# A change to a kernel

A Trainium2 kernel in raw Bass. Each change is traced through the code before it is run; then its result is given, and at the end why.

## The inputs

From the reference program:

~~~python
D_MODEL = 1024
BATCH = 1
SEQ = 512
DEPTH = 2
DEC_BATCH = 8
DEC_SEQ = 8
PAST_LEN = 2048
PAGE_SIZE = 128
N_MIXERS = 2
N_MLA_LAYERS = (DEPTH + 1) // 2
N_GLA_LAYERS = DEPTH // 2
D_FF = 2816
FFN_RESID = 0.5
EPS = 1e-6
MLA_HEADS = 8
MLA_Q_LORA = 384
MLA_KV_LORA = 256
MLA_NOPE = 128
MLA_ROPE = 64
MLA_V = 128
MLA_SCALE = (MLA_NOPE + MLA_ROPE) ** -0.5
ROPE_THETA = 10000.0
Q_BLOCK = 128
GLA_HEADS = 4
GLA_DK = D_MODEL // 2 // GLA_HEADS
GLA_DV = D_MODEL // GLA_HEADS
GLA_GATE_RANK = 16
GLA_GATE_NORM = 16.0
GLA_CHUNK = 64
kernel_name = 'hybrid_mla_gla_macaron_step'
_drawn_inputs = setup_inputs
def setup_inputs(seed: int = 0) -> dict:
    key = jax.random.key(seed)
    ks = jax.random.split(key, 24)
    n_pages = PAST_LEN // PAGE_SIZE
    n_pool = (DEC_BATCH * n_pages * 5) // 4
    def w(k, shape, fan_in):
        return jax.random.normal(k, shape, jnp.float32) * fan_in ** -0.5
    def gain(k, shape):
        return 1.0 + 0.02 * jax.random.normal(k, shape, jnp.float32)
    return {
        'x_prompt': jax.random.normal(ks[0], (BATCH, SEQ, D_MODEL), jnp.float32),
        'x_sample': jax.random.normal(ks[1], (DEC_BATCH, DEC_SEQ, D_MODEL), jnp.float32),
        'cache_ckv': jax.random.normal(ks[2], (N_MLA_LAYERS, n_pool, PAGE_SIZE, MLA_KV_LORA), jnp.float32),
        'cache_kpe': jax.random.normal(ks[3], (N_MLA_LAYERS, n_pool, PAGE_SIZE, MLA_ROPE), jnp.float32),
        'state_gla': 0.5 * jax.random.normal(ks[4], (N_GLA_LAYERS, DEC_BATCH, GLA_HEADS, GLA_DK, GLA_DV), jnp.float32),
        'page_table': jax.random.permutation(ks[5], n_pool)[:DEC_BATCH * n_pages].reshape(DEC_BATCH, n_pages).astype(jnp.int32),
        'norm_g': gain(ks[6], (DEPTH, 6, D_MODEL)),
        'ffn_w_in': w(ks[7], (DEPTH, 2, D_MODEL, 2 * D_FF), D_MODEL),
        'ffn_w_out': w(ks[8], (DEPTH, 2, D_FF, D_MODEL), D_FF),
        'mla_w_down': w(ks[9], (N_MLA_LAYERS, D_MODEL, MLA_Q_LORA + MLA_KV_LORA + MLA_ROPE), D_MODEL),
        'mla_g_q': gain(ks[10], (N_MLA_LAYERS, MLA_Q_LORA)),
        'mla_w_uq': w(ks[11], (N_MLA_LAYERS, MLA_Q_LORA, MLA_HEADS * (MLA_NOPE + MLA_ROPE)), MLA_Q_LORA),
        'mla_g_kv': gain(ks[12], (N_MLA_LAYERS, MLA_KV_LORA)),
        'mla_w_uk': w(ks[13], (N_MLA_LAYERS, MLA_KV_LORA, MLA_HEADS, MLA_NOPE), MLA_KV_LORA),
        'mla_w_uv': w(ks[14], (N_MLA_LAYERS, MLA_KV_LORA, MLA_HEADS, MLA_V), MLA_KV_LORA),
        'mla_w_o': w(ks[15], (N_MLA_LAYERS, MLA_HEADS * MLA_V, D_MODEL), MLA_HEADS * MLA_V),
        'gla_w_in': w(ks[16], (N_GLA_LAYERS, D_MODEL, 2 * GLA_HEADS * GLA_DK + 2 * GLA_HEADS * GLA_DV), D_MODEL),
        'gla_w_gk1': w(ks[17], (N_GLA_LAYERS, D_MODEL, GLA_GATE_RANK), D_MODEL),
        'gla_w_gk2': w(ks[18], (N_GLA_LAYERS, GLA_GATE_RANK, GLA_HEADS * GLA_DK), GLA_GATE_RANK),
        'gla_b_gk': 0.1 * jax.random.normal(ks[19], (N_GLA_LAYERS, GLA_HEADS * GLA_DK), jnp.float32),
        'gla_g_norm': gain(ks[20], (N_GLA_LAYERS, GLA_DV)),
        'gla_w_o': w(ks[21], (N_GLA_LAYERS, GLA_HEADS * GLA_DV, D_MODEL), GLA_HEADS * GLA_DV),
    }
def setup_inputs(seed=0):
    import zlib
    import numpy as np
    out = dict(_drawn_inputs(seed))
    spreads = {}
    factors = {'mla_g_q': 2.794, 'gla_g_norm': 5.458}
    for name, (base, spread) in spreads.items():
        noise = np.random.default_rng([zlib.crc32(name.encode()), seed]).standard_normal(out[name].shape)
        drawn = base * np.exp(spread * noise) if base else spread * noise
        out[name] = __import__('jax').numpy.asarray(drawn.astype(out[name].dtype))
    for name, factor in factors.items():
        out[name] = (out[name] * factor).astype(out[name].dtype)
    return out
~~~

## The kernel

This version passes the check below. Parts that the changes do not touch are left out, as marked.

~~~python
from contextlib import ExitStack
import numpy as np
import concourse.bass as bass
from concourse import mybir
F32 = mybir.dt.float32
F32R = mybir.dt.float32r
ALU = mybir.AluOpType
ACT = mybir.ActivationFunctionType
AX = mybir.AxisListType
P = 128
D_MODEL, SEQ, DEC_BATCH, DEC_SEQ = 1024, 512, 8, 8
D_FF = 2816
EPS = 1e-6
FFN_RESID = 0.5
DT = D_MODEL // P
FT = D_FF // P
TOK = SEQ + DEC_BATCH * DEC_SEQ
HALF = TOK // 2
SLOTS = 3
SLOT_W = 8 * P
OUT_SPLIT = (8, 7, 7)
RING = 6
HEADS, NOPE, ROPE, VD = 8, 128, 64, 128
Q_LORA, KV_LORA = 384, 256
QT, KT = Q_LORA // P, KV_LORA // P
# ... lines 26 to 31 left out
ATT = HEADS * QB
MLA_IN = QT + KT + 1
# ... lines 34 to 39 stand in the diff
SP_PAGES = 2
KEYS = 4 * PAGE
# ... lines 42 to 53 left out
def hybrid_step(nc, io, stages=STAGES):
    pre_gain = PRE_GAIN
    post_gain = [None] + POST_GAIN
    with ExitStack() as ctx:
        def sem(name):
            return ctx.enter_context(nc.semaphore(name))
        at = [(nc.sbuf_base + 63) // 64 * 64]
        def sb(name, shape, dt=F32, offset=None):
            if offset is None:
                offset = at[0]
                at[0] += (int(np.prod(shape[1:])) * 4 + 31) // 32 * 32
            return nc.alloc_sbuf_tensor_at(name, shape, dt, offset=offset)
        psum = ctx.enter_context(nc.psum_tensor("psum", [P, 8, 512], F32))
        bank = [psum[:, i, :] for i in range(8)]
        h = sb("h", [P, DT, TOK])
        x_at = at[0]
        x_hi = sb("x_hi", [P, DT, TOK], F32R)
        x_lo = sb("x_lo", [P, DT, TOK], F32R)
        g_at = at[0]
# ... lines 73 to 78 left out
        r_pre = sb("r_pre", [P, TOK])
        acc = sb("acc", [P, TOK])
        work_at = at[0]
        work = sb("work", [P, 4, HALF])
        sqp = sb("sqp", [P, 2, HALF])
# ... lines 84 to 87 left out
        eps_d, eps_q, eps_kv, one_c = (sb(n, [P, 1]) for n in ("eps_d", "eps_q", "eps_kv", "one_c"))
        tail_at = at[0]
# ... lines 90 to 95 stand in the diff
        kn = sb("kn", [P, HEADS, SEQ], offset=g_at + 16 * W4)
        v_at = g_at + 16 * W4 + HEADS * SEQ * 4
        cq_hi = sb("cq_hi", [P, QT, TOK], F32R, offset=v_at)
        cq_lo = sb("cq_lo", [P, QT, TOK], F32R, offset=v_at + QT * W4)
# ... lines 100 to 177 left out
        s_hi, s_lo = sem("s_hi"), sem("s_lo")
        s_used = sem("s_used")
        s_unit, s_evicted = sem("s_unit"), sem("s_evicted")
        s_silu, s_gu, s_guhi, s_gulo = sem("s_silu"), sem("s_gu"), sem("s_guhi"), sem("s_gulo")
        s_sq, s_acc = sem("s_sq"), sem("s_acc")
        s_stat, s_root = sem("s_stat"), sem("s_root")
# ... lines 184 to 190 stand in the diff
        s_cq, s_cqhi, s_cqlo = sem("s_cq"), sem("s_cqhi"), sem("s_cqlo")
        s_ckv, s_kvhi, s_kvlo = sem("s_ckv"), sem("s_kvhi"), sem("s_kvlo")
# ... lines 193 to 197 left out
        s_cache = [[sem(f"s_cache{i}_{g}") for g in range(GROUPS)] for i in range(SLOTS)]
        s_cache_p = [[sem(f"s_cache_p{i}_{g}") for g in range(GROUPS)] for i in range(SLOTS)]
# ... lines 200 to 202 left out
        g_const, g_gain = sem("g_const"), sem("g_gain")
# ... lines 204 to 215 left out
        H = [slice(0, HALF), slice(HALF, TOK)]
        FB, FO = 2 * FT, DT * len(OUT_SPLIT)
        n_st = len(stages)
        n_blocks = {"ffn": FB + FO, "mla": MLA_BLOCKS, "gla": GLA_BLOCKS}
        n_units = {"ffn": 4 * FT + 2 * DT, "mla": MLA_UNITS, "gla": GLA_UNITS}
        first_block = [sum(n_blocks[k] for k in stages[:i]) for i in range(n_st + 1)]
        first_unit = [sum(n_units[k] for k in stages[:i]) for i in range(n_st + 1)]
        ffn_no = [sum(k == "ffn" for k in stages[:i]) for i in range(n_st)]
# ... lines 224 to 242 stand in the diff
                g_plan += [("cum", hd, 0) for hd in range(GH + 1)]
            if j == 11:
                g_plan += [("kt", t, 0) for t in range(TT)]
            while j >= 12 and spread and (j + 1 - 12) * (GH * (LEVELS + 1)) > (GH * (LEVELS + 1) - len(spread)) * (GLA_IN - 12):
                kind, hd, lv = spread.pop(0)
                g_plan.append((kind, hd, lv))
                if lv >= 4:
# ... lines 250 to 263 stand in the diff
            if kind in ("lev", "levs") and lv < LEVELS:
# ... lines 265 to 290 left out
        def _(sp):
# ... lines 292 to 297 left out
            def ffn(st):
                b0, f = first_block[st], ffn_no[st]
# ... lines 300 to 378 left out
        def _(act):
            def split_hi(slot, landed, used=None):
                act.wait_ge(s_raw[slot], landed)
                if used is not None:
                    act.wait_ge(*used)
                act.activation(w_hi[slot][:, :], raw[slot][:, :], ACT.Copy).then_inc(s_hi, 1)
            def landed(n):
                return 16 * (n // SLOTS + 1)
            def root(count, dst, hf):
                act.wait_ge(s_stat, count)
                act.activation(dst, bank[6 + hf][:, 0:HALF], ACT.Sqrt, bias=eps_d[:, 0:1]).then_inc(s_root, 1)
            def chain(b, hf, ks=range(DT)):
                for k in ks:
                    c = 2 * DT * b + DT * hf + k
                    if b == 0:
                        act.wait_ge(s_h_in, 16 * (hf + 1))
                        act.wait_ge(s_gain, 2)
                    else:
                        act.wait_ge(s_hnew, c - 2 * DT + 1)
# ... lines 398 to 438 stand in the diff
                    used = (s_unit, v0 + 2 * m) if c == 0 else (s_used, 2 * DT * f + 2 * m + c)
                    split_hi(n % SLOTS, landed(n) + 16 * m, used)
                with act.Fori(0, DT - 1) as m:
# ... lines 442 to 447 left out
                square(y_ffn, m, 0, v0 + 2 * m + 1)
                root(stat_post[b] + 1, work[:, 2, :], 0)
                if b < n_st:
                    chain(b, 0, range(0, 4))
# ... lines 452 to 489 stand in the diff
                    act.wait_ge(s_evicted, u0 + pair_unit(j, 1) + 1)
                    act.activation(down_sq[:, j, :], down[:, j, :], ACT.Square).then_inc(s_dsq, 1)
                for j in range(2):
                    dst, eps = ((r_q, eps_q), (r_kv, eps_kv))[j]
                    for hf in range(2):
                        act.wait_ge(s_unit, u0 + M_SUM + 2 * j + hf + 1)
                        act.activation(dst[:, H[hf]], bank[(u0 + M_SUM + 2 * j + hf) % RING][:, 0:HALF], ACT.Sqrt,
                                       bias=eps[:, 0:1]).then_inc(s_mroot, 1)
                for j in range(QT):
                    act.wait_ge(s_cq, j + 1)
                    act.activation(cq_hi[:, j, :], down[:, j, :], ACT.Copy).then_inc(s_cqhi, 1)
                for j in range(KT):
                    act.wait_ge(s_ckv, j + 1)
                    act.activation(kv_hi[:, j, :], ckv[:, j, :], ACT.Copy).then_inc(s_kvhi, 1)
# ... lines 504 to 540 left out
                for bp in range(PAIRS):
# ... lines 542 to 554 left out
                    for f in (1, 3):
# ... lines 556 to 558 left out
                        act.activation(pt_s[:, 4 * f:4 * f + 4, :], bank[f].rearrange("p (g q) -> p g q", q=P),
                                       ACT.Copy).then_inc(s_fa, 1)
                act.wait_ge(s_so, 1)
                act.activation(x_hi[:, :, SEQ:TOK], bank[4].rearrange("p (h q) -> p h q", h=HEADS),
                               ACT.Copy).then_inc(s_ohi, 1)
                mix_out(st, n0 + MLA_BLOCKS - DT, u0 + M_O)
            def gla(st):
                n0, u0 = first_block[st], first_unit[st]
                def split_n(j):
                    split_hi((n0 + j) % SLOTS, landed(n0 + j), (s_unit, u0 + gla_used[j - 3]))
                def level_exp(i):
                    if i < N_X:
                        hd, lv = x_of(i)
# ... lines 572 to 579 stand in the diff
                        split_n(a + 2)
# ... lines 581 to 612 left out
                for m in range(DT):
# ... lines 614 to 616 left out
                    act.activation(o_sq[:, m, :], o_t[:, m, :], ACT.Square).then_inc(g_osq, 1)
                for hd in range(GH):
                    for hf in range(2):
                        u = u0 + G_SUM + 2 * hd + hf
                        act.wait_ge(s_unit, u + 1)
                        act.activation(o_r[:, hd, H[hf]], bank[u % RING][:, 0:HALF], ACT.Sqrt,
                                       bias=eps_v[:, 0:1]).then_inc(g_root, 1)
                for m in range(DT):
                    act.wait_ge(g_og, m + 1)
                    act.activation(x_hi[:, m, :], o_t[:, m, :], ACT.Copy).then_inc(g_ohi, 1)
                mix_out(st, n0 + GLA_IN, u0 + G_O)
            split_hi(0, 16)
# ... lines 629 to 635 stand in the diff
        def _(pool):
            def split_lo(slot, n1):
                pool.wait_ge(s_hi, n1)
                pool.tensor_tensor(w_lo[slot][:, :], raw[slot][:, :], w_hi[slot][:, :].bitcast(F32),
# ... lines 640 to 656 stand in the diff
                with pool.Fori(0, (FT - 1) // 3) as i:
                    for j in range(6):
                        n = b0 + 4 + j
                        split_lo(n % SLOTS, n + 1 + 6 * i)
                n0 = b0 + FB
                with pool.Fori(0, DT - 1) as m:
                    for c in range(3):
                        split_lo((n0 + c + 2) % SLOTS, n0 + c + 3 + 3 * m)
# ... lines 665 to 686 stand in the diff
                    low(n0 + j)
                load_pages(pool, first_unit[st], s_cache_p, SP_PAGES, 4)
                mix_out(st, n0 + MLA_BLOCKS - DT)
            def gla(st):
                n0 = first_block[st]
                def k_mul(i):
                    if i < N_X:
                        hd, lv = x_of(i)
                        pool.wait_ge(g_exp, i + 1)
# ... lines 696 to 701 stand in the diff
                        low(n0 + a + 2)
# ... lines 703 to 705 left out
                    if kind == "lev":
# ... lines 707 to 709 left out
                        if c > 0:
# ... lines 711 to 713 left out
                            pool.tensor_tensor(att_p[:, a, :], att_p[:, a, :], masked[:, n_a % 2, :], ALU.add).then_inc(g_att, 1)
                            n_a += 1
                    if kind == "levs" and c > 4:
# ... lines 717 to 719 left out
                        pool.tensor_tensor(att_s[:, a, :], att_s[:, a, :], masked_s[:, n_s % 2, :], ALU.add).then_inc(g_att_s, 1)
# ... lines 721 to 726 left out
                    last.then_inc(g_own, 1)
# ... lines 728 to 736 stand in the diff
        def _(dve):
# ... lines 738 to 749 left out
            def x_low(b, hf, k):
                dve.wait_ge(s_xhi, 2 * DT * b + DT * hf + k + 1)
                gk = pre_gain[b] * DT + k
# ... lines 753 to 758 stand in the diff
                dve.reciprocal(rst, rst).then_inc(s_rst, 1)
                dve.wait_ge(s_rst, 2 * (b - 1) + hf + 1)
                for k in range(DT + 2):
                    if k < DT:
                        gk = post_gain[b] * DT + k
                        dve.scalar_tensor_tensor(out=y[:, k, H[hf]], in0=y[:, k, H[hf]], scalar=gain_s[:, gk:gk + 1],
                                                 in1=rst, op0=ALU.mult, op1=ALU.mult).then_inc(s_yn, 1)
                    if 1 <= k <= DT:
                        dve.wait_ge(s_yn, 2 * DT * (b - 1) + DT * hf + k)
                        dve.tensor_tensor(h[:, k - 1, H[hf]], h[:, k - 1, H[hf]], y[:, k - 1, H[hf]],
                                          ALU.add).then_inc(s_hnew, 1)
                    if k >= 2 and b < n_st:
                        x_low(b, hf, k - 2)
            def evict(u, dst, hf, bk, r=P):
                dve.wait_ge(s_unit, u + 1)
                dve.tensor_tensor(dst, bank[bk][0:r, 0:HALF], r_pre[0:r, H[hf]], ALU.mult).then_inc(s_evicted, 1)
            def r_ready(b, hf):
                dve.wait_ge(s_root, stat_pre[b] + hf + 1)
                dve.reciprocal(r_pre[:, H[hf]], r_pre[:, H[hf]]).then_inc(s_rpre, 1)
                dve.wait_ge(s_rpre, 2 * b + hf + 1)
            def out_unit(st, y, m, hf, u, bk, sq_n, acc_n):
                dve.wait_ge(s_unit, u + 1)
                dve.tensor_copy(y[:, m, H[hf]], bank[bk][:, 0:HALF]).then_inc(s_evicted, 1)
                dve.wait_ge(s_sq, sq_n)
                if acc_n is None:
                    dve.tensor_copy(acc[:, H[hf]], work[:, hf, :]).then_inc(s_acc, 1)
# ... lines 785 to 790 stand in the diff
                dve.tensor_tensor(work[:, 2 + hf, :], work[:, hf, :], work[:, 2 + hf, :], ALU.mult).then_inc(s_gu, 1)
            def gate_low(q, hf, pi):
                dve.wait_ge(s_guhi, q + 1)
                dve.tensor_tensor(gu_lo[:, pi, H[hf]], work[:, 2 + hf, :], gu_hi[:, pi, H[hf]].bitcast(F32),
                                  ALU.subtract).then_inc(s_gulo, 1)
            def ffn(st):
                u0, f = first_unit[st], ffn_no[st]
# ... lines 798 to 821 stand in the diff
                with dve.Fori(0, 2) as i:
                    for m in range(1, 4):
# ... lines 824 to 855 stand in the diff
                dve.wait_ge(s_mla_c, 48)
                dve.wait_ge(s_evicted, u0 + 2 * MLA_IN)
                t_k = [work[0:ROPE, 2 * i:2 * i + 2, :].rearrange("p a b -> p (a b)") for i in range(2)]
                dve.tensor_tensor(t_k[0], down[0:ROPE, MLA_IN - 1, :], rope_tab[0:ROPE, :], ALU.mult).then_inc(s_rt, 1)
                dve.tensor_tensor(t_k[1], down[ROPE:P, MLA_IN - 1, :], rope_tab[ROPE:P, :], ALU.mult).then_inc(s_rt, 1)
# ... lines 861 to 863 left out
                dve.tensor_tensor(kpe[:, :], t_k[0], t_k[1], ALU.add).then_inc(s_kpe, 1)
# ... lines 865 to 1008 left out
            def gla(st):
# ... lines 1010 to 1014 left out
                def in_evict(j, hf, u):
                    bk = bank[u % RING]
# ... lines 1017 to 1027 left out
                def level_dif(i):
                    if i < N_X:
                        hd, lv = x_of(i)
                        x1, x2, _ = halves(xl[i % 3], lv)
                        g1, g2, ref = halves(cum[:, hd, :], lv)
                        if i >= 3:
                            dve.wait_ge(s_unit, u0 + lev_unit[i - 3] + 1)
                        dve.tensor_tensor(x1, ref, g1, ALU.subtract).then_inc(g_dif, 1)
                        dve.tensor_tensor(x2, g2, ref, ALU.subtract).then_inc(g_dif, 1)
                def q_mul(i):
                    if i < N_X:
                        hd, lv = x_of(i)
                        dve.wait_ge(g_exp, i + 1)
# ... lines 1041 to 1051 stand in the diff
                for (kind, a, c), un in zip(g_plan, g_unit):
                    u = u0 + un
                    bk = bank[u % RING]
# ... lines 1055 to 1057 left out
                    if kind in ("gate", "cum", "kt", "lev", "levs", "vt"):
                        dve.wait_ge(s_unit, u + 1)
                    if kind == "gate":
# ... lines 1061 to 1063 left out
                        dve.tensor_copy(zc[0:r, a % 2, :], bk[0:r, :]).then_inc(s_evicted, 1)
# ... lines 1065 to 1175 left out
                    dve.wait_ge(g_store[i], 32 if i + SS < DEC_BATCH else 16)
                mix_out(st, u0 + G_O)
# ... lines 1178 to 1183 stand in the diff
        def _(pe):
            def three(out, w, x, start, stop):
                (wh, wl), (xh, xl) = w, x
                pe.matmul(out, wh, xh, start=start, stop=False)
                pe.matmul(out, wh, xl, start=False, stop=False)
                return pe.matmul(out, wl, xh, start=False, stop=stop)
            def weights(slot, c0, n=P):
                return w_hi[slot][:, c0:c0 + n], w_lo[slot][:, c0:c0 + n]
            def free(u):
                if not (isinstance(u, int) and u < RING):
# ... lines 1194 to 1232 stand in the diff
                    k0 = sum(OUT_SPLIT[:c])
                    for k in range(OUT_SPLIT[c]):
                        last = three(bank[bk][:, 0:HALF], weights(slot, k * P),
# ... lines 1236 to 1238 left out
                def out_tile(m, more):
                    for c in range(3):
                        n = n0 + 3 * m + c
                        pe.wait_ge(s_lo, n + 1 + 3 * more)
# ... lines 1243 to 1256 left out
                for hf in range(2):
                    free(v1 + hf)
                    for c in range(3):
                        if hf == 0:
                            pe.wait_ge(s_lo, n1 + c + 1)
                        last = out_part(c, hf, (n1 + c) % SLOTS, (v1 + hf) % RING)
                        if hf == 1:
                            if c < 2:
                                last.then_inc(s_used, 1)
                            if c == 0:
                                pe.wait_ge(s_acc, 2 * DT * (st + 1) - 1)
                                pe.wait_ge(s_rpre, 2 * st + 2)
# ... lines 1269 to 1300 stand in the diff
                        free(u)
                        x_unit(u % RING, (n0 + j) % SLOTS, hf).then_inc(s_unit, 1)
                for lo, hi in ((0, QT), (QT, QT + KT)):
                    pe.wait_ge(s_dsq, hi)
                    for hf in range(2):
# ... lines 1306 to 1310 left out
                        last.then_inc(s_unit, 1)
# ... lines 1312 to 1476 left out
                pe.wait_ge(s_olo, HEADS + 1)
# ... lines 1478 to 1484 stand in the diff
                    bk = bank[u % RING]
                    if kind == "in":
                        pe.wait_ge(s_lo, n0 + a + 1)
                        for hf in range(2):
                            free(u + hf)
                            x_unit((u + hf) % RING, (n0 + a) % SLOTS, hf).then_inc(s_unit, 1)
                        continue
                    free(u)
                    if kind == "gate":
                        r = rows_of(a)
                        pe.wait_ge(g_const, 64)
                        pe.wait_ge(g_gain, 2)
                        last = pe.matmul(bk[0:r, :], z_t[0:GATE_ONE + 1, a * P:a * P + r], gk2[:, :], start=True, stop=True)
                    elif kind == "cum":
                        pe.wait_ge(g_gate, 2 * TT)
                        for i in range(QB if a < GH else GH):
                            if a < GH:
                                last = pe.matmul(bk[:, i * P:(i + 1) * P], gate[:, i, a * DK:(a + 1) * DK], tri[:, 0:P],
# ... lines 1503 to 1592 left out
def rotary_tables():
    half = ROPE // 2
# ... lines 1595 to 1685 left out
~~~

## The check

Each version is built for the chip and then run in the instruction-level simulator with its race detector on. The run must end, and the outputs must be finite and agree with the reference within bounds. A version can fail by a data race, a semaphore race, a deadlock, NaN or inf, wrong values, a read of memory that it has not written, or a refusal by the build. The simulator fills memory that was never written with NaN and refuses most reads of bytes that still belong to an earlier tile.

## Change 1, to the kernel above

~~~diff
--- before.py
+++ after.py
@@ -34,6 +34,8 @@
 MLA_BLOCKS = MLA_IN + HEADS + 2 + 2 + DT
 MLA_UNITS = 2 * MLA_IN + 4 + 4 * HEADS + HEADS + 2 * QB + KT + 2 * DT
 LOOK = 4
+HEAD = 3
+TAIL = DT - 3
 S_BANK = (0, 1, 6, 7)
 PAIRS = DEC_BATCH // 2
 GROUPS = PAGES // 4
@@ -90,6 +92,7 @@
         y_ffn = sb("y_ffn", [P, DT, TOK], offset=x_at + DT * TOK * 4)
         y_mix = sb("y_mix", [P, DT, TOK], offset=g_at)
         W4 = TOK * 4
+        sq8 = sb("sq8", [P, DT, TOK], offset=g_at + DT * W4)
         qn = sb("qn", [P, HEADS, TOK], offset=g_at)
         qpe = sb("qpe", [ROPE, HEADS, TOK], offset=g_at + 8 * W4)
         down = sb("down", [P, MLA_IN, TOK], offset=g_at + 16 * W4)
@@ -184,7 +187,7 @@
         s_rst, s_rpre = sem("s_rst"), sem("s_rpre")
         s_yn, s_hnew = sem("s_yn"), sem("s_hnew")
         s_xhi, s_xlo = sem("s_xhi"), sem("s_xlo")
-        s_hsq, s_hacc = sem("s_hsq"), sem("s_hacc")
+        s_hsq, s_hacc, s_tree = sem("s_hsq"), sem("s_hacc"), sem("s_tree")
         s_out = sem("s_out")
         s_mla_c, s_ukt, s_uvf = sem("s_mla_c"), sem("s_ukt"), sem("s_uvf")
         s_dsq, s_mroot, s_mg = sem("s_dsq"), sem("s_mroot"), sem("s_mg")
@@ -224,19 +227,20 @@
         stat_pre = [4 * b for b in range(n_st + 1)]
         stat_post = [None] + [4 * b - 2 for b in range(1, n_st + 1)]
         def pair_unit(j, hf):
-            return 2 * hf + j if j < 2 else 2 * j + hf
+            return HEAD * hf + j if j < HEAD else 2 * j + hf
         M_SUM = 2 * MLA_IN
         M_Q = M_SUM + 4
         M_K = M_Q + 4 * HEADS
         M_V = M_K + HEADS
         M_L = M_V + 2 * QB
         M_O = M_L + KT
-        mla_used = ([3, 4] + [2 * j + 2 for j in range(2, MLA_IN)] + [M_Q + 4 * i + 4 for i in range(HEADS)]
+        mla_used = ([4, 5, 6] + [2 * j + 2 for j in range(HEAD, MLA_IN)] + [M_Q + 4 * i + 4 for i in range(HEADS)]
                     + [M_K + 4, M_K + 8] + [M_V + 4, M_V + 8])
         g_plan = []
         spread = [("lev", hd, lv) for hd in range(GH) for lv in range(LEVELS + 1)]
         for j in range(2, GLA_IN):
-            g_plan.append(("in", j, 0))
+            if j >= HEAD:
+                g_plan.append(("in", j, 0))
             if j == 2:
                 g_plan += [("gate", t, 0) for t in range(TT)]
             if j == 5:
@@ -250,14 +254,14 @@
                     g_plan.append(("levs", hd, lv))
         g_plan += [("vt", t, c) for t in range(TT) for c in range(2)]
         assert not spread
-        g_unit, u = [], 4
+        g_unit, u = [], 2 * HEAD
         for kind, _, _ in g_plan:
             g_unit.append(u)
             u += 2 if kind == "in" else 1
         G_SUM = u
         G_O = G_SUM + 2 * GH
         assert G_O + 2 * DT == GLA_UNITS, (G_O + 2 * DT, GLA_UNITS)
-        gla_used = [3, 4] + [u + 2 for (kind, _, _), u in zip(g_plan, g_unit) if kind == "in"]
+        gla_used = [4, 5, 6] + [u + 2 for (kind, _, _), u in zip(g_plan, g_unit) if kind == "in"]
         N_X = GH * LEVELS
         lev_unit = [0] * N_X
         for (kind, hd, lv), un in zip(g_plan, g_unit):
@@ -398,41 +402,60 @@
                     gk = pre_gain[b] * DT + k
                     act.activation(x_hi[:, k, H[hf]], h[:, k, H[hf]], ACT.Identity,
                                    scale=gain_s[:, gk:gk + 1]).then_inc(s_xhi, 1)
-                    if c >= 2:
-                        act.wait_ge(s_hacc, c - 1)
-                    act.activation(sqp[:, c % 2, :], h[:, k, H[hf]], ACT.Square).then_inc(s_hsq, 1)
-            def roots_pre(st):
-                root(stat_pre[st] + 1, r_pre[:, H[0]], 0)
-                root(stat_pre[st] + 2, r_pre[:, H[1]], 1)
+                    act.activation(sq8[:, k, H[hf]], h[:, k, H[hf]], ACT.Square).then_inc(s_hsq, 1)
+            def root_pre(st, hf):
+                root(stat_pre[st] + hf + 1, r_pre[:, H[hf]], hf)
+            def second_half(b):
+                chain(b, 1, range(0, 4))
+                root_pre(b, 0)
+                chain(b, 1, range(4, 8))
             def silu(u, hf):
                 act.wait_ge(s_evicted, u + 1)
                 act.activation(work[:, hf, :], work[:, hf, :], ACT.Silu).then_inc(s_silu, 1)
             def gate_hi(n, i, hf):
                 act.wait_ge(s_gu, n + 1)
                 act.activation(gu_hi[:, i, H[hf]], work[:, 2 + hf, :], ACT.Copy).then_inc(s_guhi, 1)
-            def square(y, m, hf, ev, acc_n=None):
+            def square(y, m, hf, ev):
                 act.wait_ge(s_evicted, ev)
-                if acc_n is not None:
-                    act.wait_ge(s_acc, acc_n)
+                act.activation(work[:, hf, :], y[:, m, H[hf]], ACT.Square).then_inc(s_sq, 1)
+            def evict_square(y, m, hf, u, before):
+                act.wait_ge(s_unit, u + 1)
+                act.wait_ge(s_evicted, u)
+                act.activation(y[:, m, H[hf]], bank[u % RING][:, 0:HALF], ACT.Copy).then_inc(s_evicted, 1)
+                act.wait_ge(s_acc, before)
+                act.wait_ge(s_evicted, u + 1)
                 act.activation(work[:, hf, :], y[:, m, H[hf]], ACT.Square).then_inc(s_sq, 1)
             def ffn(st):
                 b0, u0, f = first_block[st], first_unit[st], ffn_no[st]
                 q0 = 2 * FT * f
-                roots_pre(st)
+                def split_n(j, used):
+                    n = b0 + j
+                    split_hi(n % SLOTS, landed(n), (s_unit, u0 + used))
                 silu(u0, 0)
+                root_pre(st, 1)
                 gate_hi(q0, 0, 0)
-                split_hi((b0 + 3) % SLOTS, landed(b0 + 3), (s_unit, u0 + 3))
-                silu(u0 + 2, 1)
+                split_n(3, 4)
+                split_n(4, 5)
+                split_n(5, 6)
+                silu(u0 + 3, 1)
                 gate_hi(q0 + 1, 0, 1)
-                with act.Fori(0, (FT - 1) // 3) as i:
-                    for p in range(1, 4):
-                        n = b0 + 2 * p + 2
-                        split_hi(n % SLOTS, landed(n) + 32 * i, (s_unit, u0 + 4 * p + 12 * i))
-                        for hf in range(2):
-                            silu(u0 + 4 * p + hf + 12 * i, hf)
-                        split_hi((n + 1) % SLOTS, landed(n + 1) + 32 * i, (s_unit, u0 + 4 * p + 2 + 12 * i))
-                        for hf in range(2):
-                            gate_hi(q0 + 2 * p + hf + 6 * i, p + 3 * i, hf)
+                for hf in range(2):
+                    silu(u0 + 2 + 3 * hf, hf)
+                for hf in range(2):
+                    gate_hi(q0 + 2 + hf, 1, hf)
+                def pair(p, i):
+                    n = b0 + 2 * p + 2
+                    split_hi(n % SLOTS, landed(n) + 32 * i, (s_unit, u0 + 4 * p + 12 * i))
+                    for hf in range(2):
+                        silu(u0 + 4 * p + hf + 12 * i, hf)
+                    split_hi((n + 1) % SLOTS, landed(n + 1) + 32 * i, (s_unit, u0 + 4 * p + 2 + 12 * i))
+                    for hf in range(2):
+                        gate_hi(q0 + 2 * p + hf + 6 * i, p + 3 * i, hf)
+                pair(2, 0)
+                pair(3, 0)
+                with act.Fori(0, (FT - 4) // 3) as i:
+                    for p in range(4, 7):
+                        pair(p, i)
                 n0, v0 = b0 + FB, u0 + 4 * FT
                 def split_out(m, c):
                     n = n0 + c + 2
@@ -452,38 +475,40 @@
                     split_out(m, 1)
                     chain(b, 0, range(4, 8))
                     split_out(m, 2)
-                square(y_ffn, m, 1, v0 + 2 * m + 2)
+                evict_square(y_ffn, m, 1, v0 + 2 * m + 1, 2 * DT * st + 2 * m)
                 root(stat_post[b] + 2, work[:, 3, :], 1)
                 if b < n_st:
                     n = first_block[b] + 2
                     split_hi(n % SLOTS, landed(n), (s_unit, first_unit[b]))
-                    chain(b, 1)
+                    second_half(b)
             def mix_out(st, n0, v0):
-                with act.Fori(0, 2) as i:
-                    for m in range(3):
-                        n = n0 + m + 2
-                        split_hi(n % SLOTS, landed(n) + 16 * i, (s_unit, v0 + 2 * m + 6 * i))
-                        for hf in range(2):
-                            square(y_mix, m + 3 * i, hf, v0 + 2 * m + hf + 1 + 6 * i)
-                a0, b = 2 * DT * st, st + 1
-                n = n0 + DT
-                split_hi(n % SLOTS, landed(n), (s_unit, v0 + 12))
-                square(y_mix, 6, 0, v0 + 13)
-                square(y_mix, 7, 0, v0 + 14, a0 + 13)
+                a0, b, t0 = 2 * DT * st, st + 1, v0 + 2 * TAIL
+                def split_n(j, used):
+                    n = n0 + j
+                    split_hi(n % SLOTS, landed(n), (s_unit, used))
+                for m in range(TAIL):
+                    split_n(m + 2, v0 + 2 * m)
+                    for hf in range(2):
+                        square(y_mix, m, hf, v0 + 2 * m + hf + 1)
+                split_n(TAIL + 2, t0)
+                for j in range(3):
+                    square(y_mix, TAIL + j, 0, t0 + j + 1)
                 root(stat_post[b] + 1, work[:, 2, :], 0)
                 chain(b, 0, range(0, 4))
-                split_hi((n + 1) % SLOTS, landed(n + 1), (s_unit, v0 + 15))
+                split_n(DT, t0 + 4)
+                evict_square(y_mix, TAIL, 1, t0 + 3, a0 + 2 * TAIL)
                 chain(b, 0, range(4, 8))
-                square(y_mix, 6, 1, v0 + 15)
-                square(y_mix, 7, 1, v0 + 16, a0 + 15)
+                split_n(DT + 1, t0 + 5)
+                for j in range(1, 3):
+                    evict_square(y_mix, TAIL + j, 1, t0 + 3 + j, a0 + 2 * TAIL + 3 + j)
+                split_n(DT + 2, t0 + 6)
                 root(stat_post[b] + 2, work[:, 3, :], 1)
-                split_hi((n + 2) % SLOTS, landed(n + 2), (s_unit, v0 + 16))
-                chain(b, 1)
+                second_half(b)
             def mla(st):
                 n0, u0 = first_block[st], first_unit[st]
                 def split_n(j):
                     split_hi((n0 + j) % SLOTS, landed(n0 + j), (s_unit, u0 + mla_used[j - 3]))
-                roots_pre(st)
+                root_pre(st, 1)
                 for j in range(3, MLA_IN + 3):
                     split_n(j)
                 for j in range(QT + KT):
@@ -572,8 +597,9 @@
                         n = TOK if lv >= 4 else SEQ
                         act.wait_ge(g_dif, 2 * (i + 1))
                         act.activation(xl[i % 3][:, 0:n], xl[i % 3][:, 0:n], ACT.Exp).then_inc(g_exp, 1)
-                roots_pre(st)
+                root_pre(st, 1)
                 split_n(3)
+                split_n(4)
                 xi = 0
                 for (kind, a, c), u in zip(g_plan, g_unit):
                     if kind == "in" and a + 2 < GLA_IN + 2:
@@ -629,7 +655,7 @@
             split_hi(1, 16)
             chain(0, 0)
             split_hi(2, 16)
-            chain(0, 1)
+            second_half(0)
             for st, kind in enumerate(stages):
                 {"ffn": ffn, "mla": mla, "gla": gla}[kind](st)
         @blk.gpsimd
@@ -640,17 +666,6 @@
                                    ALU.subtract).then_inc(s_lo, 1)
             def low(n):
                 split_lo(n % SLOTS, n + 1)
-            def hacc(b, hf, ks=range(DT)):
-                for k in ks:
-                    c = 2 * DT * b + DT * hf + k
-                    pool.wait_ge(s_hsq, c + 1)
-                    if k == 0:
-                        if b > 0:
-                            pool.wait_ge(s_rst, 2 * (b - 1) + hf + 1)
-                        pool.tensor_copy(acc[:, H[hf]], sqp[:, c % 2, :]).then_inc(s_hacc, 1)
-                    else:
-                        pool.wait_ge(s_hacc, c)
-                        pool.tensor_tensor(acc[:, H[hf]], acc[:, H[hf]], sqp[:, c % 2, :], ALU.add).then_inc(s_hacc, 1)
             def ffn(st):
                 b0 = first_block[st]
                 low(b0 + 3)
@@ -665,22 +680,16 @@
                 n1 = n0 + 3 * (DT - 1)
                 low(n1 + 2)
                 if st + 1 < n_st:
-                    hacc(st + 1, 0, range(0, 4))
                     low(n1 + 3)
-                    hacc(st + 1, 0, range(4, 8))
                     low(n1 + 4)
                     low(n1 + 5)
-                    hacc(st + 1, 1)
             def mix_out(st, n0):
                 with pool.Fori(0, 2) as i:
                     for m in range(3):
                         split_lo((n0 + m + 2) % SLOTS, n0 + m + 3 + 3 * i)
                 low(n0 + DT)
-                hacc(st + 1, 0, range(0, 4))
                 low(n0 + DT + 1)
-                hacc(st + 1, 0, range(4, 8))
                 low(n0 + DT + 2)
-                hacc(st + 1, 1)
             def mla(st):
                 n0 = first_block[st]
                 for j in range(3, MLA_BLOCKS - DT + 2):
@@ -696,6 +705,7 @@
                         first = halves(xl[i % 3], lv)[0]
                         pool.tensor_tensor(first, first, halves(qk[:, GH + hd, :], lv)[0], ALU.mult).then_inc(g_xk, 1)
                 low(n0 + 3)
+                low(n0 + 4)
                 xi = n_a = n_s = 0
                 for (kind, a, c), u in zip(g_plan, g_unit):
                     if kind == "in":
@@ -728,9 +738,7 @@
                 mix_out(st, n0 + GLA_IN)
             low(0)
             low(1)
-            hacc(0, 0)
             low(2)
-            hacc(0, 1)
             for st, kind in enumerate(stages):
                 {"ffn": ffn, "mla": mla, "gla": gla}[kind](st)
         @blk.vector
@@ -753,6 +761,14 @@
                 dve.scalar_tensor_tensor(out=x_lo[:, k, H[hf]], in0=h[:, k, H[hf]], scalar=gain_s[:, gk:gk + 1],
                                          in1=x_hi[:, k, H[hf]].bitcast(F32), op0=ALU.mult,
                                          op1=ALU.subtract).then_inc(s_xlo, 1)
+            def tree(b, hf):
+                dve.wait_ge(s_hsq, 2 * DT * b + DT * (hf + 1))
+                t = 2 * (2 * b + hf)
+                for i, n in enumerate((4, 2)):
+                    dve.tensor_tensor(sq8[:, 0:n, H[hf]], sq8[:, 0:n, H[hf]], sq8[:, n:2 * n, H[hf]],
+                                      ALU.add).then_inc(s_tree, 1)
+                    dve.wait_ge(s_tree, t + i + 1)
+                dve.tensor_tensor(acc[:, H[hf]], sq8[:, 0, H[hf]], sq8[:, 1, H[hf]], ALU.add).then_inc(s_hacc, 1)
             def post(b, hf, y):
                 rst = work[:, 2 + hf, :]
                 dve.wait_ge(s_root, stat_post[b] + hf + 1)
@@ -785,6 +801,10 @@
                 else:
                     dve.wait_ge(s_acc, acc_n)
                     dve.tensor_tensor(acc[:, H[hf]], acc[:, H[hf]], work[:, hf, :], ALU.add).then_inc(s_acc, 1)
+            def acc_unit(hf, sq_n, acc_n):
+                dve.wait_ge(s_sq, sq_n)
+                dve.wait_ge(s_acc, acc_n)
+                dve.tensor_tensor(acc[:, H[hf]], acc[:, H[hf]], work[:, hf, :], ALU.add).then_inc(s_acc, 1)
             def gate_up(q, hf, ev):
                 dve.wait_ge(s_silu, q + 1)
                 dve.wait_ge(s_evicted, ev)
@@ -798,24 +818,40 @@
                 q0 = 2 * FT * f
                 for hf in range(2):
                     r_ready(st, hf)
-                    evict(u0 + 2 * hf, work[:, hf, :], hf, (u0 + 2 * hf) % RING)
-                    evict(u0 + 2 * hf + 1, work[:, 2 + hf, :], hf, (u0 + 2 * hf + 1) % RING)
-                    gate_up(q0 + hf, hf, u0 + 2 * hf + 2)
+                    u = u0 + HEAD * hf
+                    evict(u, work[:, hf, :], hf, u % RING)
+                    evict(u + 1, work[:, 2 + hf, :], hf, (u + 1) % RING)
+                    if hf == 0:
+                        tree(st, 1)
+                    gate_up(q0 + hf, hf, u + 2)
+                    dve.wait_ge(s_gu, q0 + hf + 1)
+                    evict(u + 2, work[:, hf, :], hf, (u + 2) % RING)
                 for hf in range(2):
                     gate_low(q0 + hf, hf, 0)
-                with dve.Fori(0, (FT - 1) // 3) as i:
-                    for p in range(1, 4):
-                        u = u0 + 4 * p
-                        q = q0 + 2 * p
-                        for hf in range(2):
-                            evict(u + hf + 12 * i, work[:, hf, :], hf, (u + hf) % RING)
-                        for hf in range(2):
-                            dve.wait_ge(s_gulo, q + hf - 1 + 6 * i)
-                            evict(u + 2 + hf + 12 * i, work[:, 2 + hf, :], hf, (u + 2 + hf) % RING)
-                            gate_up(q + hf + 6 * i, hf, u + 3 + hf + 12 * i)
-                            if hf == 1:
-                                gate_low(q + 6 * i, 0, p + 3 * i)
-                        gate_low(q + 1 + 6 * i, 1, p + 3 * i)
+                for hf in range(2):
+                    u = u0 + 2 * HEAD + hf
+                    dve.wait_ge(s_gulo, q0 + hf + 1)
+                    evict(u, work[:, 2 + hf, :], hf, u % RING)
+                    gate_up(q0 + 2 + hf, hf, u + 1)
+                for hf in range(2):
+                    gate_low(q0 + 2 + hf, hf, 1)
+                def pair(p, i):
+                    u = u0 + 4 * p
+                    q = q0 + 2 * p
+                    for hf in range(2):
+                        evict(u + hf + 12 * i, work[:, hf, :], hf, (u + hf) % RING)
+                    for hf in range(2):
+                        dve.wait_ge(s_gulo, q + hf - 1 + 6 * i)
+                        evict(u + 2 + hf + 12 * i, work[:, 2 + hf, :], hf, (u + 2 + hf) % RING)
+                        gate_up(q + hf + 6 * i, hf, u + 3 + hf + 12 * i)
+                        if hf == 1:
+                            gate_low(q + 6 * i, 0, p + 3 * i)
+                    gate_low(q + 1 + 6 * i, 1, p + 3 * i)
+                pair(2, 0)
+                pair(3, 0)
+                with dve.Fori(0, (FT - 4) // 3) as i:
+                    for p in range(4, 7):
+                        pair(p, i)
                 v0, a0 = u0 + 4 * FT, 2 * DT * st
                 for hf in range(2):
                     out_unit(st, y_ffn, 0, hf, v0 + hf, (v0 + hf) % RING, a0 + hf + 1, None)
@@ -824,32 +860,40 @@
                         for hf in range(2):
                             n = 2 * m + hf + 6 * i
                             out_unit(st, y_ffn, m + 3 * i, hf, v0 + n, (v0 + 2 * m + hf) % RING, a0 + n + 1, a0 + n - 1)
-                for hf in range(2):
-                    n = 2 * DT - 2 + hf
-                    out_unit(st, y_ffn, DT - 1, hf, v0 + n, (v0 + n) % RING, a0 + n + 1, a0 + n - 1)
-                    post(st + 1, hf, y_ffn)
+                n = 2 * DT - 2
+                out_unit(st, y_ffn, DT - 1, 0, v0 + n, (v0 + n) % RING, a0 + n + 1, a0 + n - 1)
+                post(st + 1, 0, y_ffn)
+                acc_unit(1, a0 + n + 2, a0 + n + 1)
+                if st + 1 < n_st:
+                    tree(st + 1, 0)
+                post(st + 1, 1, y_ffn)
             def mix_out(st, v0):
                 a0 = 2 * DT * st
                 for hf in range(2):
                     out_unit(st, y_mix, 0, hf, v0 + hf, (v0 + hf) % RING, a0 + hf + 1, None)
-                for m in range(1, 6):
+                for m in range(1, TAIL):
                     for hf in range(2):
                         n = 2 * m + hf
                         out_unit(st, y_mix, m, hf, v0 + n, (v0 + n) % RING, a0 + n + 1, a0 + n - 1)
-                for hf in range(2):
-                    for j in range(2):
-                        n = 12 + 2 * hf + j
-                        before = a0 + n if j else a0 + 11 + hf
-                        out_unit(st, y_mix, 6 + j, hf, v0 + n, (v0 + n) % RING, a0 + n + 1, before)
-                    post(st + 1, hf, y_mix)
+                for j in range(3):
+                    n = 2 * TAIL + j
+                    out_unit(st, y_mix, TAIL + j, 0, v0 + n, (v0 + n) % RING, a0 + n + 1, a0 + n)
+                post(st + 1, 0, y_mix)
+                for j in range(3):
+                    n = 2 * TAIL + 3 + j
+                    acc_unit(1, a0 + n + 1, a0 + n)
+                tree(st + 1, 0)
+                post(st + 1, 1, y_mix)
             def mla(st):
                 u0 = first_unit[st]
                 for hf in range(2):
+                    if hf == 1:
+                        tree(st, 1)
                     r_ready(st, hf)
-                    for j in range(2):
+                    for j in range(HEAD):
                         u = u0 + pair_unit(j, hf)
                         evict(u, down[:, j, H[hf]], hf, u % RING)
-                for j in range(2, MLA_IN):
+                for j in range(HEAD, MLA_IN):
                     for hf in range(2):
                         u = u0 + pair_unit(j, hf)
                         evict(u, down[:, j, H[hf]], hf, u % RING)
@@ -1041,11 +1085,12 @@
                         second = halves(xl[i % 3], lv)[1]
                         dve.tensor_tensor(second, second, halves(qk[:, hd, :], lv)[1], ALU.mult).then_inc(g_xq, 1)
                 for hf in range(2):
+                    if hf == 1:
+                        tree(st, 1)
                     r_ready(st, hf)
                     if hf == 0:
-                        dve.wait_ge(s_hacc, 2 * DT * (st + 1))
                         dve.memset(z_t[GATE_ONE:GATE_ONE + 1, :], 1.0).then_inc(g_gain, 1)
-                    for j in range(2):
+                    for j in range(HEAD):
                         u = u0 + pair_unit(j, hf)
                         in_evict(j, hf, u)
                 xi = 0
@@ -1178,6 +1223,8 @@
             for hf in range(2):
                 for k in range(DT):
                     x_low(0, hf, k)
+                if hf == 0:
+                    tree(0, 0)
             for st, kind in enumerate(stages):
                 {"ffn": ffn, "mla": mla, "gla": gla}[kind](st)
         @blk.tensor
@@ -1194,39 +1241,71 @@
                     pe.wait_ge(s_evicted, u - (RING - 1))
             def free_soon(u):
                 pe.wait_ge(s_evicted, u - (RING - 3))
-            def x_unit(bk, slot, hf, wait_x=None):
+            def x_unit(bk, slot, hf):
                 for k in range(DT):
-                    if wait_x is not None:
-                        pe.wait_ge(s_xlo, wait_x + k + 1)
                     last = three(bank[bk][:, 0:HALF], weights(slot, k * P), (x_hi[:, k, H[hf]], x_lo[:, k, H[hf]]),
                                  k == 0, k == DT - 1)
                 return last
             def stat(hf):
                 pe.matmul(bank[6 + hf][:, 0:HALF], ones[:, :], acc[:, H[hf]], start=True, stop=True).then_inc(s_stat, 1)
-            def in_pair(st):
+            def in_head(st):
                 b0, u0 = first_block[st], first_unit[st]
-                for hf in range(2):
-                    for j in range(2):
-                        u = u0 + 2 * hf + j
+                after_mix = st > 0 and stages[st - 1] != "ffn"
+                def unit_k(j, hf, k):
+                    u = u0 + HEAD * hf + j
+                    last = three(bank[u % RING][:, 0:HALF], weights((b0 + j) % SLOTS, k * P),
+                                 (x_hi[:, k, H[hf]], x_lo[:, k, H[hf]]), k == 0, k == DT - 1)
+                    if k == DT - 1:
+                        last.then_inc(s_unit, 1)
+                def half(hf, js):
+                    for j in js:
                         if hf == 0:
                             pe.wait_ge(s_lo, b0 + j + 1)
-                        free(u)
-                        last = x_unit(u % RING, (b0 + j) % SLOTS, hf, 2 * DT * st + DT * hf if j == 0 else None)
-                        last.then_inc(s_unit, 1)
-                    pe.wait_ge(s_hacc, 2 * DT * st + DT * (hf + 1))
-                    stat(hf)
+                        free(u0 + HEAD * hf + j)
+                    for k in range(DT):
+                        if js[0] == 0:
+                            pe.wait_ge(s_xlo, 2 * DT * st + DT * hf + k + 1)
+                        for j in js:
+                            unit_k(j, hf, k)
+                def stats_between():
+                    if st > 0:
+                        pe.wait_ge(s_acc, 2 * DT * st)
+                        stat(1)
+                    pe.wait_ge(s_hacc, 2 * st + 1)
+                    stat(0)
+                if after_mix:
+                    half(0, (0, 1))
+                    half(0, (2,))
+                    stats_between()
+                else:
+                    half(0, (0,))
+                    stats_between()
+                    half(0, (1,))
+                    half(0, (2,))
+                half(1, (0, 1, 2))
+                pe.wait_ge(s_hacc, 2 * st + 2)
+                stat(1)
             def ffn(st):
                 b0, u0, f = first_block[st], first_unit[st], ffn_no[st]
-                in_pair(st)
-                with pe.Fori(0, (FT - 1) // 3) as i:
-                    for p in range(1, 4):
-                        for g in range(2):
-                            n = b0 + 2 * p + g
-                            pe.wait_ge(s_lo, n + 1 + 6 * i)
-                            for hf in range(2):
-                                u = u0 + 4 * p + 2 * g + hf
-                                free_soon(u + 12 * i)
-                                x_unit(u % RING, n % SLOTS, hf).then_inc(s_unit, 1)
+                in_head(st)
+                for hf in range(2):
+                    u = u0 + 2 * HEAD + hf
+                    pe.wait_ge(s_lo, b0 + HEAD + 1)
+                    free(u)
+                    x_unit(u % RING, (b0 + HEAD) % SLOTS, hf).then_inc(s_unit, 1)
+                def pair(p, i):
+                    for g in range(2):
+                        n = b0 + 2 * p + g
+                        pe.wait_ge(s_lo, n + 1 + 6 * i)
+                        for hf in range(2):
+                            u = u0 + 4 * p + 2 * g + hf
+                            free_soon(u + 12 * i)
+                            x_unit(u % RING, n % SLOTS, hf).then_inc(s_unit, 1)
+                pair(2, 0)
+                pair(3, 0)
+                with pe.Fori(0, (FT - 4) // 3) as i:
+                    for p in range(4, 7):
+                        pair(p, i)
                 n0, v0 = b0 + FB, u0 + 4 * FT
                 pe.wait_ge(s_gulo, 2 * FT * (f + 1))
                 def out_part(c, hf, slot, bk):
@@ -1269,32 +1348,31 @@
                                 stat(0)
                         if c == 2:
                             last.then_inc(s_unit, 1)
-                pe.wait_ge(s_acc, 2 * DT * (st + 1))
-                stat(1)
+                if st + 1 == n_st:
+                    pe.wait_ge(s_acc, 2 * DT * (st + 1))
+                    stat(1)
             def mix_out(st, n0, v0):
-                for m in range(6):
+                for m in range(TAIL):
                     pe.wait_ge(s_lo, n0 + m + 1)
                     for hf in range(2):
                         u = v0 + 2 * m + hf
                         free(u)
                         x_unit(u % RING, (n0 + m) % SLOTS, hf).then_inc(s_unit, 1)
                 for hf in range(2):
-                    for j in range(2):
-                        u = v0 + 12 + 2 * hf + j
+                    for j in range(3):
+                        u = v0 + 2 * TAIL + 3 * hf + j
                         if hf == 0:
-                            pe.wait_ge(s_lo, n0 + 6 + j + 1)
+                            pe.wait_ge(s_lo, n0 + TAIL + j + 1)
                         free(u)
-                        x_unit(u % RING, (n0 + 6 + j) % SLOTS, hf).then_inc(s_unit, 1)
+                        x_unit(u % RING, (n0 + TAIL + j) % SLOTS, hf).then_inc(s_unit, 1)
                         if hf == 1 and j == 0:
-                            pe.wait_ge(s_acc, 2 * DT * st + 14)
+                            pe.wait_ge(s_acc, 2 * DT * st + 2 * TAIL + 3)
                             pe.wait_ge(s_rpre, 2 * st + 2)
                             stat(0)
-                pe.wait_ge(s_acc, 2 * DT * st + 16)
-                stat(1)
             def mla(st):
                 n0, u0 = first_block[st], first_unit[st]
-                in_pair(st)
-                for j in range(2, MLA_IN):
+                in_head(st)
+                for j in range(HEAD, MLA_IN):
                     pe.wait_ge(s_lo, n0 + j + 1)
                     for hf in range(2):
                         u = u0 + pair_unit(j, hf)
@@ -1478,7 +1556,7 @@
                 mix_out(st, n0 + MLA_BLOCKS - DT, u0 + M_O)
             def gla(st):
                 n0, u0 = first_block[st], first_unit[st]
-                in_pair(st)
+                in_head(st)
                 xi = 0
                 for (kind, a, c), un in zip(g_plan, g_unit):
                     u = u0 + un
~~~

### Trace

1. Hunks, in order.
 - `HEAD = 3`, `TAIL = 5`.
 - `sq8`, 8 tiles at `g_at + 8*W4`.
 - New semaphore `s_tree`.
 - `pair_unit`, `mla_used`, `g_plan`, `g_unit`, `gla_used` for a three-block head.
 - ACT: `chain` squares into `sq8`; `second_half`; `evict_square` evicts PSUM; ffn head and `mix_out` reordered.
 - Pool: `hacc` removed, `low(n0 + 4)` added for gla.
 - DVE: `tree`, `acc_unit`, ffn head, tails.
 - DVE gla: a wait before the `z_t` memset removed.
 - PE: `in_head`, moved `stat(1)`, tails of five plus three.

2. Unit numbering. Head units are `HEAD*hf + j`: half 0 is 0..2, half 1 is 3..5. Blocks 0, 1, 2 end at units 3, 4, 5, so `[4, 5, 6]` is right. Block 3 has units 6 and 7, and `2*j + 2` gives 8. For gla, `u = 2 * HEAD` starts at 6 and `in` begins at j = 3, so totals stay the same. ACT splits 3 and 4, then `a + 2` from 5; Pool does `low` 3, 4, then 5. The orders agree.

3. FFN blocks. ACT splits 3, 4, 5, then pairs 2 and 3 take 6..9, and 6 trips of p = 4..6 take 10..45. Pool does 3, then 7 trips of six: 4..45. Each ACT trip adds 6 blocks, two per slot, hence `32 * i`. `pair(2)` block 6 waits `u0+8`: block 3 ended at unit 7. Block 7 waits `u0+10`: block 4 ended at unit 9. Last trip, p = 6, i = 5: block 44 waits `u0+84`, and block 41 ended at 83. All close.

4. FFN head by value. DVE evicts u0, u0+1 into `work[0]`, `work[2]`, runs `tree(st,1)`, `gate_up`, waits `s_gu`, then evicts u0+2 over `work[0]`. Half 1 uses u0+3, 4, 5. `silu(u0+3,1)` waits `s_evicted >= u0+4`; the later silus wait u0+3 and u0+6. `s_silu` counts 1..4 match `gate_up` q0..q0+3. Then u0+6 waits `s_gulo >= q0+1` before overwriting `work[2]`. `pair(2)` waits `q0+3`, which is the low part of q0+2. PE `free_soon(u0+8)` wants 5 evictions, available without any later unit.

5. Could the head deadlock? ACT does `silu(u0)`, then `root_pre(st,1)`, which needs PE's last `stat(1)`; that needs `s_hacc 2st+2` from `tree(st,1)`, which DVE reaches after two evictions. PE's half 1 needs `free(u0+5)`, one eviction. For r_pre half 0, `root_pre(b,0)` sits within `second_half`, after four chain steps. PE needs `s_xlo` of half 0 and `tree(b,0)`, both placed in DVE before `post(...,1)` or, at the start, before the second x_low group. No cycle.

6. Count of `s_stat`: post half 0, post half 1, pre half 0, pre half 1 give 4b-1, 4b, 4b+1, 4b+2. With `st > 0`, `stats_between` issues `stat(1)` then `stat(0)`; the final ffn issues its own `stat(1)`. ACT's roots run in the same order. Banks 6 and 7 are rewritten only after `s_hacc`, which follows ACT squares queued after the earlier root.

7. Is `s_evicted`, now raised by two engines, ambiguous? `evict_square` has `act.wait_ge(s_evicted, u)` before its Copy, so DVE's increments up to u have landed. In mix_out, t0 = v0+10: DVE takes t0..t0+2, ACT t0+3..t0+5. DVE's next eviction follows `r_ready`, thus a root that ACT issued later and PE's statistics after `s_acc`. ffn: DVE takes v0+14, ACT v0+15. The increments cannot swap.

8. Tail of mix_out: split j = 7 waits t0 (block 4 ended at unit v0+9); 8, 9, 10 wait t0+4, 5, 6, the ends of blocks 5, 6, 7. Squares give `s_sq` 11, 12, 13 for half 0 and 14..16 for half 1. `evict_square` waits `s_acc` 13, 14, 15; `acc_unit` waits `s_sq` 14, 15, 16 and `s_acc` 13, 14, 15. PE's `stat(0)` waits 13. DVE's `post(...,0)` needs chain steps 4..7, which ACT runs after t0+3 only, with `s_acc` 13 already reached. It drains.

9. `square` loses its `s_acc` wait. Can `square(y_mix, TAIL+1, 0, t0+2)` overwrite `work[0]` while DVE adds unit t0's square? DVE's order is add t0, then copy t0+1 with `s_evicted`. The Trainium skill says the VectorE queue is strict FIFO and normally drains between operations, but warns that program order is no data-visibility fence for a following read. Here the earlier access is a read and a later instruction's completion is awaited by another engine. The unchanged rows also depend on this: `add(m,0)` is followed by copies, and `square(m+1,0)` waits only for `copy(m+1,0)`, since `add(m,1)` waits `s_acc` through add(m-1,1). The adjacent distance is smaller, so a small doubt remains; completion of the FIFO successor covers it.

10. `sq8` addresses. y_mix takes tiles 0..7 from g_at, `sq8` 8..15, `down` from 16. At ffn's end PE may still read `gu` half 1 while ACT writes only `H[0]` columns; `second_half` follows the root of the final statistics. The offset of `gu_hi` is left out; column separation holds if it starts on a tile boundary of g_at. qpe shares 8..15 and is needed only after the tree. Later gate_hi writes follow `root_pre(st,1)`, hence the tree. All eight squares are written before `tree`: it waits `2*DT*b + DT*(hf+1)`. Both levels wait `s_tree` t+1, t+2.

11. `acc` reuse: `tree(b,0)` follows half-0 squares, which follow the post root and thus PE's read. Half 1 likewise. The chip takes fp32 `tensor_tensor` with two SBUF inputs, both starting at partition 0, so no quadrant hazard.

12. The removed `s_hacc` wait before the `z_t` memset: in the old code it covered Pool's last reads of `sqp`, which no printed line uses now. z_t's offset is left out. Waits on `s_hacc` in printed lines all use the new scale.

13. Interleaved accumulation in `half(1, (0,1,2))`: three groups lie in three banks, (u0+3..5) % 6. The PSUM page says clearing by the first matmul is per bank, so groups do not erase each other. Increments come in order j = 0, 1, 2 at k = 7.

14. The counts, slots and tails close on paper. The riskiest new access is ACT's eviction with a shared `s_evicted`, closed by `act.wait_ge(s_evicted, u)`; next is the `sq8` overlay, with some offsets unseen. The forecast is a pass.

Verdict before the run: it passes the check (chance of passing: 80 in 100).

### Result

The version failed with a data race.

~~~text
RaceCondition: Single-core race (core 0)
READ(z_t_143) without proper synchronization with prior op WRITE(z_t_143) which is DVE instruction #1342, but this READ is only synchronized with DVE instructions through #1341.
Prior Instruction I-8388 : DVE TensorTensor wait:S[s_unit]>=398 out=[dt.float32@z_t_143_set+288:[[576, 32], [1, 288]]] in=[dt.float32@psum_set+512:[[4096, 32], [1, 288]], dt.float32@r_pre_63_set+288:[[576, 32], [1, 288]]] op=AluOpType.mult  update:S[s_evicted]++1
Current Instruction I-16959 :  PE Matmult wait:S[g_gain]>=2 out=[dt.float32@psum_set:[[4096, 128], [1, 512]]] in=[dt.float32@gk2_144_set:[[512, 33], [1, 512]], dt.float32@z_t_143_set+256:[[576, 33], [1, 128]]] start_tensor_calc=True stop_tensor_calc=True tile_size=(64, 128) tile_position=(0, 0)  update:S[s_unit]++1
~~~

## Trying a fix

The prior write is DVE's eviction of unit 397 (`s_unit` >= 398, bank 1) into `z_t` columns 288 to 575: block 0, half 1, likely `u0 + 3` with `u0` = 394. The PE read starts at column 256, so it is gate tile 2, unit `u0 + 8` = 402, bank 0. Its `free(u)` waits `s_evicted` >= 397, one short of the 398 that this eviction brings; `g_gain` >= 2 says nothing of it. Formerly block 0's second half was `u0 + 2`, and the same wait covered it. `return HEAD * hf + j if j < HEAD` moved it one unit later. Tiles 0 and 1 read only half 0; tile 3's free reaches 398. The gate must itself wait for `pair_unit(0, 1)`'s eviction where its columns pass `HALF`, which keeps the three-block head.

~~~diff
--- before.py
+++ after.py
@@ -1573,4 +1573,6 @@
                         pe.wait_ge(g_const, 64)
                         pe.wait_ge(g_gain, 2)
+                        if a * P + r > HALF:
+                            pe.wait_ge(s_evicted, u0 + pair_unit(0, 1) + 1)
                         last = pe.matmul(bk[0:r, :], z_t[0:GATE_ONE + 1, a * P:a * P + r], gk2[:, :], start=True, stop=True)
                     elif kind == "cum":
~~~

Gate tiles 2 and later now wait for `s_evicted` >= `u0 + 4`, 398, which only the completed half-1 eviction brings. No deadlock follows: that eviction needs unit `u0 + 3` and PE's second `stat(1)`, both issued inside `in_head` before any gate. No count or space changes. The remaining risk is a second fault later in the gla stage or its overlays, since several offsets are left out; the ffn and mla stages before it already ran, which favours a pass. Chance of passing: 83 in 100.

The patched version passed the check.

The run confirms that a wait for count `u0 + 4` before gate tile 2 orders the read, which bears out block 0 as the writer of `z_t`; the first try had to infer this, with the stage order left out. The patch cures the fault and gives up no part of the change: for tiles 3 and 4 `free(u)` already asks as much. The patched version was not run on a chip. The printed lines show no other place to mend.

## Why change 1 failed

The bank wait in `free(u)` had ordered the data too, by accident of the numbering. The architecture page says engines synchronise only through semaphores, and none of PE's waits before this read covers the eviction. Ordering a read behind its write by a semaphore is the rule, from that page and the message.

The trace in hindsight. Step 2 stopped short, though its counts are right. It recounted the `in` blocks, noted that `u = 2 * HEAD` starts at 6, and concluded that totals stay the same. It never asked what the gates, now first in `g_plan`, read. Step 12 came to `z_t` but looked only at the memset.

The check was available in print: the gate's only waits were `free(u)`, `g_const` and `g_gain`, and the memset that gives one of the two raises of `g_gain` sits in half 0. The count that `free` gave at tile 2 covers only half 0's three units. Whichever head block fills `z_t`, its half 1 now has count u0+4, u0+5 or u0+6, so the short count could be found without the left-out lines. The other raise of `g_gain` is in left-out lines; that it does not cover the eviction is shown by the message, where the read waits for `g_gain` >= 2 and still races.

Step 5 also miscounts: `free(u0+5)` waits for u0, so it needs no eviction of this stage, not one. That did not alter its conclusion. Step 8 misreads one wait: the three `evict_square` calls wait for `s_acc` 10, 14 and 15, since the first passes `a0 + 2 * TAIL`; 10 is the last half-1 add before the tail, so that wait is enough. Step 6 claims too much: only the pre statistics wait for `s_hacc`, while the post ones wait for `s_acc` and, for half 0, `s_rpre`, which follows the pre roots.

To carry over. When units are renumbered around a ring, check every consumer that relied on a bank-free wait to order its data: recompute the count that wait gives and compare it with the count of the eviction that writes the bytes read.
